# A change to a kernel

A Trainium2 kernel in raw Bass. Each change is traced through the code before it is run; then its result is given, and at the end why.

## The inputs

From the reference program:

~~~python
D_MODEL = 1024
BATCH = 1
SEQ = 512
DEPTH = 2
DEC_BATCH = 1
DEC_SEQ = 64
PAST_LEN = 1024
CHUNK = 64
MIX = D_MODEL
A_HEADS = 8
A_KV_HEADS = 2
A_HEAD_DIM = (MIX // 2) // A_HEADS
WINDOW = 128
WINDOW_CHUNKS = WINDOW // CHUNK
ROPE_THETA = 500000.0
ROPE_DIM = A_HEAD_DIM // 4
M_HEADS = 4
M_HEAD_DIM = (MIX // 2) // M_HEADS
D_FF = 4 * D_MODEL
NORM_EPS = 1e-6
NEG = -1e30
A_Q = A_HEADS * A_HEAD_DIM
A_KV = A_KV_HEADS * A_HEAD_DIM
M_W = M_HEADS * M_HEAD_DIM
IN_COLS = A_Q + 2 * A_KV + 4 * M_W + 2 * M_HEADS
kernel_name = 'hymba_mlstm_swa_sink_streaming_step'
_drawn_inputs = setup_inputs
def setup_inputs(seed: int = 0) -> dict:
    key = jax.random.key(seed)
    ks = jax.random.split(key, 20)
    f32 = jnp.float32
    nrm = lambda k, s: jax.random.normal(k, s, dtype=f32)
    gate_b = jnp.concatenate([
        0.1 * nrm(ks[9], (DEPTH, M_HEADS)),
        jnp.linspace(3.0, 6.0, M_HEADS, dtype=f32)[None, :] + 0.1 * nrm(ks[10], (DEPTH, M_HEADS))], axis=-1)
    return {
        'x_prompt': nrm(ks[0], (BATCH, SEQ, D_MODEL)),
        'x_sample': nrm(ks[1], (DEC_BATCH, DEC_SEQ, D_MODEL)),
        'cache_k': nrm(ks[2], (DEPTH, DEC_BATCH, WINDOW, A_KV_HEADS, A_HEAD_DIM)),
        'cache_v': nrm(ks[3], (DEPTH, DEC_BATCH, WINDOW, A_KV_HEADS, A_HEAD_DIM)),
        'state_C': 0.1 * nrm(ks[4], (DEPTH, DEC_BATCH, M_HEADS, M_HEAD_DIM, M_HEAD_DIM)),
        'state_n': 0.1 * nrm(ks[5], (DEPTH, DEC_BATCH, M_HEADS, M_HEAD_DIM)),
        'state_m': 0.5 * nrm(ks[6], (DEPTH, DEC_BATCH, M_HEADS)),
        'norm1_g': 1.0 + 0.02 * nrm(ks[7], (DEPTH, D_MODEL)),
        'w_in': nrm(ks[8], (DEPTH, D_MODEL, IN_COLS)) * D_MODEL ** -0.5,
        'gate_b': gate_b,
        'attn_sink': 0.5 * nrm(ks[11], (DEPTH, A_HEADS)),
        'mnorm_g': 1.0 + 0.02 * nrm(ks[12], (DEPTH, M_W)),
        'w_out': nrm(ks[13], (DEPTH, MIX, D_MODEL)) * MIX ** -0.5,
        'norm2_g': 1.0 + 0.02 * nrm(ks[14], (DEPTH, D_MODEL)),
        'w_up': nrm(ks[15], (DEPTH, D_MODEL, D_FF)) * D_MODEL ** -0.5,
        'w_down': nrm(ks[16], (DEPTH, D_FF, D_MODEL)) * D_FF ** -0.5,
        'final_g': 1.0 + 0.02 * nrm(ks[17], (D_MODEL,)),
    }
def setup_inputs(seed=0):
    import zlib
    import numpy as np
    out = dict(_drawn_inputs(seed))
    spreads = {}
    factors = {'attn_sink': 8.0, 'mnorm_g': 5.29, 'final_g': 8.245, 'norm2_g': 2.972}
    for name, (base, spread) in spreads.items():
        noise = np.random.default_rng([zlib.crc32(name.encode()), seed]).standard_normal(out[name].shape)
        drawn = base * np.exp(spread * noise) if base else spread * noise
        out[name] = __import__('jax').numpy.asarray(drawn.astype(out[name].dtype))
    for name, factor in factors.items():
        out[name] = (out[name] * factor).astype(out[name].dtype)
    return out
~~~

## The kernel

This version passes the check below. Parts that the changes do not touch are left out, as marked.

~~~python
from contextlib import ExitStack
import concourse.bass as bass
from concourse import mybir
F32 = mybir.dt.float32
F32R = mybir.dt.float32r
ALU = mybir.AluOpType
ACT = mybir.ActivationFunctionType
AX = mybir.AxisListType
P = 128
DM = 1024
KT = DM // P
SEQ, DEC = 512, 64
T = SEQ + DEC
HALF = T // 2
DEPTH = 2
L = 64
NC = T // L
SAMPLE = NC - 1
NP = (NC + 1) // 2
WIN = 128
AH, AG, AD = 8, 2, 64
AJ = AH // AG
MH, MD = 4, 128
AQ, AKV, MW = AH * AD, AG * AD, MH * MD
COL_K, COL_V = AQ, AQ + AKV
COL_MQ = AQ + 2 * AKV
COL_MK, COL_MV, COL_MO = COL_MQ + MW, COL_MQ + 2 * MW, COL_MQ + 3 * MW
# ... lines 28 to 31 left out
EPS = 1e-6
# ... lines 33 to 35 left out
E_TOP, E_LOW = 1e30, 1e-36
# ... lines 37 to 46 left out
UP = GROUPS * KT // 2
C_ID, C_ONE, C_COS, C_SIN = 0, 128, 256, 832
# ... lines 49 to 54 stand in the diff
    c[:, C_ID:C_ID + P] = np.eye(P)
    c[:, C_ONE:C_ONE + P] = 1.0
# ... lines 57 to 82 left out
def hymba_step(nc, inputs, outs):
# ... lines 84 to 86 left out
    with ExitStack() as ctx:
        def sem(name):
            return ctx.enter_context(nc.semaphore(name))
        base = (nc.sbuf_base + 63) // 64 * 64
        top = [base]
        def place(name, shape, dt=F32, where=None):
            size = 4
            for n in shape[1:]:
                size *= n
            off = top[0] if where is None else where
            if where is None:
                top[0] += (size + 31) // 32 * 32
                assert top[0] <= nc.sbuf_usable_end, (name, top[0] - nc.sbuf_usable_end)
            return nc.alloc_sbuf_tensor_at(name, shape, dt, offset=off)
# ... lines 101 to 108 left out
        xl_off = hh_off - KT * T * 4
# ... lines 110 to 124 left out
        tmp = [place(f"tmp{i}", [P, T]) for i in range(3)]
# ... lines 126 to 130 left out
        mix = place("mix", [P, 2, T], where=tmp_off)
        t2f = mix[:, :, :].rearrange("p a (b t) -> p (a b) t", b=2)
# ... lines 133 to 139 stand in the diff
        gains = place("gains", [P, 56])
# ... lines 141 to 147 stand in the diff
        vwin = place("vwin", [P, NC, P])
# ... lines 149 to 152 left out
        prob = place("prob", [P, AJ, 2 * P], where=tmp_off)
        pT2 = place("pT2", [P, AJ * P], where=tmp_off + AJ * 2 * P * 4)
# ... lines 155 to 169 stand in the diff
        s34 = place("s34", [P, 4, 2 * P], where=arena + 2 * 4 * P * 4)
        xn = [place("xn_a", [P, 4, T], where=hh_off), place("xn_b", [P, 4, T], where=hl_off)]
        def row(i, q=0):
            return z[32 * q:32 * q + MH, 8 + i, :]
# ... lines 174 to 176 left out
        bi_c = [small[0:MH, 24 + l:25 + l] for l in range(DEPTH)]
# ... lines 178 to 183 stand in the diff
        psum = ctx.enter_context(nc.psum_tensor("psum", [P, 8, 512], F32))
# ... lines 185 to 218 left out
        s_gt, s_gtd = sem("s_gt"), sem("s_gtd")
# ... lines 220 to 233 stand in the diff
        s_xg, s_yt, s_yed, s_yea = sem("s_xg"), sem("s_yt"), sem("s_yed"), sem("s_yea")
# ... lines 235 to 262 left out
        def gate_pieces(c, i):
            done = []
# ... lines 265 to 284 left out
        def rows(p):
            return L if p == NP - 1 else P
        def pair_cols(p):
            return slice(p * P, p * P + rows(p))
        def old_state(p):
            return 2 if p == NP - 1 else (p - 1) % 2
# ... lines 291 to 303 left out
        def _(sp):
# ... lines 305 to 315 left out
            for l in range(DEPTH):
                for p in range(S_MLP // 2 + 1):
# ... lines 318 to 322 left out
                    dst = stage[:, n % 2, :]
# ... lines 324 to 329 left out
                    elif p in (2, 3):
                        d5 = dst.rearrange("p (k q g c) -> p k q g c", k=KT, q=2, g=AG)
                        for q in range(2):
                            for g in range(AG):
                                col = g * AJ * AD + (2 * (p - 2) + q) * AD
                                sp.dma_start(d5[:, :, q, g, :], w_in[l, :, col:col + AD].rearrange(
                                    "(k p) c -> p k c", p=P)).then_inc(s_ld[n % 2], 16)
                    elif p < 12:
                        col = COL_K if p == 1 else (COL_MK, COL_MQ, COL_MO, COL_MV)[(p - 4) // 2] + (p % 2) * 2 * P
# ... lines 339 to 376 left out
        def _(pool):
            chain = [0]
            def link(ins):
                chain[0] += 1
                ins.then_inc(s_pool, 1)
                pool.wait_ge(s_pool, chain[0])
            def squares(n):
# ... lines 384 to 386 left out
                for k in range(tiles):
# ... lines 388 to 390 left out
                    else:
                        link(nc.gpsimd.tensor_tensor(sqr[:], x[:, k, :], x[:, k, :], ALU.mult))
                        last = nc.gpsimd.tensor_tensor(ssum[:], ssum[:], sqr[:], ALU.add)
# ... lines 394 to 408 stand in the diff
            chain = [0]
            def link(ins):
                chain[0] += 1
                ins.then_inc(s_act, 1)
                act.wait_ge(s_act, chain[0])
            A = nc.scalar.activation
            zf = z[:, :, :].rearrange("p a t -> p (a t)")
            def split(g):
# ... lines 417 to 423 left out
                if s == 0:
                    act.wait_ge(s_gz, 2)
                    A(w_hi[:, g % 2, :].rearrange("p (k a b) -> p k a b", k=KT, b=32)[:, :, 0:2, 0:MH],
                      gate_raw(n), ACT.Copy).then_inc(s_hi, 1)
                    return
                k = KT if s < S_WOA or s >= S_MLP else 4
                A(w_hi[:, g % 2, :].rearrange("p (k c) -> p k c", k=k),
                  stage[:, n % 2, :].rearrange("p (k q c) -> p k q c", k=k, q=2)[:, :, (s + 1) % 2, :],
                  ACT.Copy).then_inc(s_hi, 1)
# ... lines 433 to 484 left out
            for l in range(DEPTH):
# ... lines 486 to 513 left out
                A(vwin[:, 4:8, :], psum[:, 6, :].rearrange("p (n c) -> p n c", n=4), ACT.Copy).then_inc(s_seta, 1)
# ... lines 515 to 520 left out
                def fill(kind, c, i):
                    for s in slots_done(kind, c, i):
                        split(g0 + s + 2)
                        if S_MO <= s < S_MV:
                            act.wait_ge(s_evac, TILES * l + s + 1)
                            A(z[:, 12 + s - S_MO, :], z[:, 12 + s - S_MO, :], ACT.Exp, scale=-1.0).then_inc(s_moe, 1)
                fill("s", 0, 0)
                for c in range(NC):
# ... lines 529 to 532 left out
                    for j in range(AJ):
                        A(prob[:, j, 0:nk], psum[:, 4 + j // 2, (j % 2) * (WIN + L):(j % 2) * (WIN + L) + nk], ACT.Exp,
                          bias=att_s[:, 4 + j:5 + j], scale=A_SCALE, accum_out=att_s[:, 8 + j:9 + j])
                    act.wait_ge(s_sn, a + 1)
# ... lines 537 to 544 stand in the diff
                        act.wait_ge(s_g4, l + 1)
                        with nc.allow_non_contiguous_dma(reason="four values"):
                            act.dma_start(p_m[l].rearrange("b h -> h b"), g9[0:MH, NP - 2:NP - 1]).then_inc(s_kvo, 16)
                            act.dma_start(s_m[l].rearrange("b h -> h b"), g9[0:MH, NP - 1:NP]).then_inc(s_kvo, 16)
                    fill("a", c, 0)
                    act.wait_ge(s_T, a + 1)
                    if nk > L:
                        A(pT1[:], psum[:, 6, :], ACT.Copy).then_inc(s_pt1, 1)
                    fill("a", c, 1)
                    act.wait_ge(s_pv, a + 1)
                    A(hid_h[:, 0:AJ, c * L:(c + 1) * L], psum[:, 6, 0:AJ * L].rearrange("p (j q) -> p j q", j=AJ),
                      ACT.Copy).then_inc(s_aoh, 1)
                    fill("a", c, 2)
                ch = lambda b, p: psum[:, b, 0:MH * rows(p)].rearrange("p (h t) -> p h t", h=MH)
                tt = lambda buf, p: buf[:, 0:MH * rows(p)].rearrange("p (h t) -> p h t", h=MH)
                def scores_exp(p):
                    r = rows(p)
                    act.wait_ge(s_e, NP * l + p + 1)
                    A(eexp[0:r, :, 0:r], ch(5, p)[0:r], ACT.Exp).then_inc(s_ex, 1)
# ... lines 564 to 570 stand in the diff
                act.wait_ge(s_kvo, 16 * 6 * (l + 1))
                scores_exp(0)
                token_major(0, ktok, s_tk, s_kev)
                fill("a", NC, 0)
                fill("p", 0, 0)
# ... lines 576 to 600 stand in the diff
                fill("m", NP, 0)
                act.wait_ge(s_co, 2 * (l + 1))
                for w, (co, no) in enumerate(((p_C, p_n), (s_C, s_n))):
                    act.dma_start(co[l, 0].rearrange("h v k -> v h k"),
                                  cout[:, w, :].rearrange("p (h k) -> p h k", h=MH)).then_inc(s_cno, 16)
# ... lines 606 to 608 left out
                def up_hi_raw(g, pi):
                    act.wait_ge(*up_loaded(l, g, pi))
                    A(w_tile(w_hi, slot_m), raw_of(pi)[:, :, 0:P], ACT.Copy).then_inc(s_uh, 1)
                def up_hi_s21(u, n=3):
                    act.wait_ge(s_su, 4 * u + n)
                    A(w_tile(w_hi, slot_m + 1), s21[:].rearrange("p a k c -> p (a k) c"), ACT.Copy).then_inc(s_uh, 1)
                def up_hi_s34(u):
                    act.wait_ge(s_su, 4 * u + 4)
                    A(xh[:, 0:4, HALF:HALF + 2 * P], s34[:], ACT.Copy).then_inc(s_uh, 1)
                def up_hi_a22(pi):
                    A(w6_h[:], raw_of(pi)[:, 4:8, P:2 * P], ACT.Copy).then_inc(s_uh, 1)
                def down_hi(g, i):
                    act.wait_ge(*down_loaded(l, g, i))
                    A(w_tile(w_hi, slot_m + i), tile_raw(i), ACT.Copy).then_inc(s_hi, 1)
                def even_tile(u, pi):
# ... lines 624 to 626 left out
                    A(mix[:, 0, :], mix[:, 0, :], ACT.Square).then_inc(s_ev, 1)
                    act.wait_ge(s_ev, 2 * u + 2)
                    A(hid_h[:, 2 * pi, :], mix[:, 0, :], ACT.Copy).then_inc(s_hidh, 1)
# ... lines 630 to 767 left out
            def last_factor(half):
                lo, hi = ((0, 2), (2, 5))[half]
                part = lambda at: att_s[:, at + lo:at + hi]
# ... lines 771 to 776 left out
            def last_columns(t, n, bank):
                m = P if t < 4 else DEC
                act.wait_ge(s_yt, n)
                A(zf[0:m, t * DM + 512:(t + 1) * DM], psum[0:m, bank, :], ACT.Copy,
                  scale=att_s[0:m, t:t + 1]).then_inc(s_yea, 1)
# ... lines 782 to 800 left out
        def _(dve):
            chain = [0]
            def link(ins):
                chain[0] += 1
                ins.then_inc(s_dve, 1)
                dve.wait_ge(s_dve, chain[0])
            V = nc.vector
            f = lambda ap: ap.bitcast(F32)
            def split(g):
# ... lines 810 to 821 left out
                V.tensor_tensor(pick(w_lo), src, f(pick(w_hi)), ALU.subtract).then_inc(s_lo, 1)
            def norm_tile(n, k):
                dve.wait_ge(s_xh, KT * n + k + 1)
                V.scalar_tensor_tensor(xl[:, k, :], x[:, k, :], gain(n, k), f(xh[:, k, :]),
                                       ALU.mult, ALU.subtract).then_inc(s_xl, 1)
# ... lines 827 to 835 left out
            V.memset(eps_col, EPS).then_inc(s_gain, 1)
            V.memset(small[:, 1:2], 0.0).then_inc(s_fa, 2)
            V.memset(small[:, 2:3], 0.0).then_inc(s_fd, 2)
            V.memset(small[:, 3:4], 0.0).then_inc(s_fc, 2)
# ... lines 840 to 846 stand in the diff
            def copy_x(k):
# ... lines 848 to 894 left out
            for l in range(DEPTH):
# ... lines 896 to 911 left out
                def gates_scaled():
# ... lines 913 to 916 left out
                    else:
                        dve.wait_ge(s_tile, t0 + 1)
                        V.tensor_tensor(two(row(0)), a0[0:MH], two(rms[0:MH, :]), ALU.mult)
                        V.tensor_tensor(two(row(1, 1)), a0[32:32 + MH], two(rms[32:32 + MH, :]), ALU.mult).then_inc(s_evac, 1)
# ... lines 921 to 930 left out
                else:
# ... lines 932 to 937 stand in the diff
                for j in range(AJ):
                    rotary(l, S_AQ + j, qT[:, j, :])
                    split(g0 + S_AQ + j + 2)
                by_pair = lambda r: (r[:, 0:SEQ].rearrange("p (c t) -> p c t", c=NP - 1),
                                     r[:, SEQ:T].rearrange("p (c t) -> p c t", c=1))
                last_of = lambda v: v[:, :, v.shape[2] - 1:v.shape[2]]
                col = lambda i: tuple(g9[0:MH, 16 * i + a:16 * i + b].rearrange("p (c o) -> p c o", o=1)
# ... lines 945 to 959 left out
                def gates_exponents():
                    if l:
                        dve.wait_ge(s_kvo, 16 * 6 * l)
                    for m, big, b in zip(col(0), by_pair(row(6)), by_pair(row(2))):
                        ins = V.tensor_tensor(m, last_of(big), last_of(b), ALU.add)
                    link(ins)
# ... lines 966 to 973 stand in the diff
                    ins.then_inc(s_g2, 1)
                def gates_score_rows():
                    V.tensor_scalar(ncr[0:MH, :], row(6), -1.0, None, ALU.mult)
                    link(V.tensor_copy(acl[0:MH, 0:T], row(3)))
                    V.scalar_tensor_tensor(ncr[32:32 + MH, :], row(6), -1.0, f(ncr[0:MH, :]), ALU.mult, ALU.subtract)
# ... lines 979 to 989 stand in the diff
                                    ALU.mult).then_inc(s_g4, 1)
# ... lines 991 to 993 left out
                V.tensor_copy(cst[:, 2, :, 0:MD], psum[:, 5, :].rearrange("p (h v) -> p h v", h=MH))
# ... lines 995 to 1010 left out
                def fill(kind, c, i, early=True, late=True):
                    for s, m, whole in tiles_done(kind, c, i):
                        if not early:
                            pass
                        elif s < S_WOA:
                            tile = s - S_MK + (4 if S_MO <= s < S_MV else -4 if s >= S_MV else 0)
                            plain(s, z[:, tile, :], K_SCALE if s < S_MQ else None)
                        else:
                            add_x(t0 + tile_of(s) + m, 2 * (s - S_WOA) + m)
                        if whole and late:
                            split(g0 + s + 2)
                fill("s", 0, 0)
                for c in range(NC):
# ... lines 1024 to 1030 left out
                    V.scalar_tensor_tensor(att_s[:, 4:8], att_s[:, 0:4], -A_SCALE, nsink_c[l], ALU.mult, ALU.min).then_inc(s_neg, 1)
                    dve.wait_ge(s_neg, a + 1)
                    V.tensor_tensor(att_s[:, 12:16], att_s[:, 4:8], sink_c[l], ALU.add).then_inc(s_sn, 1)
# ... lines 1034 to 1049 left out
                    cs = slice(c * L, (c + 1) * L)
                    V.tensor_tensor(hid_l[:, 0:AJ, cs], psum[:, 6, 0:AJ * L].rearrange("p (j q) -> p j q", j=AJ),
# ... lines 1052 to 1060 stand in the diff
                tt = lambda buf, p: buf[:, 0:MH * rows(p)].rearrange("p (h t) -> p h t", h=MH)
                def weighted(p):
# ... lines 1063 to 1104 stand in the diff
                                    ALU.subtract).then_inc(s_hmd, 1)
                weighted(0)
                gate_of(NC, 0)
                fill("a", NC, 0)
                fill("p", 0, 0)
# ... lines 1110 to 1147 stand in the diff
                def up_lo_raw(u, pi, n=1):
                    dve.wait_ge(s_uh, 4 * u + n)
                    V.tensor_tensor(w_tile(w_lo, slot_m), raw_of(pi)[:, :, 0:P], f(w_tile(w_hi, slot_m)),
                                    ALU.subtract).then_inc(s_uw, 1)
                def up_lo_s21(u, n=2):
                    dve.wait_ge(s_uh, 4 * u + n)
                    V.tensor_tensor(w_tile(w_lo, slot_m + 1), s21[:].rearrange("p a k c -> p (a k) c"),
                                    f(w_tile(w_hi, slot_m + 1)), ALU.subtract).then_inc(s_uw, 1)
                def up_lo_s34(u, n=3):
                    dve.wait_ge(s_uh, 4 * u + n)
                    V.tensor_tensor(xl[:, 0:4, HALF:HALF + 2 * P], s34[:], f(xh[:, 0:4, HALF:HALF + 2 * P]),
                                    ALU.subtract).then_inc(s_uw, 1)
                def up_lo_a22(u, pi):
                    dve.wait_ge(s_uh, 4 * u + 4)
                    V.tensor_tensor(w6_l[:], raw_of(pi)[:, 4:8, P:2 * P], f(w6_h[:]), ALU.subtract).then_inc(s_uw, 1)
                def up_sums(g, pi, v, swapped=False):
# ... lines 1164 to 1171 left out
                    V.tensor_tensor(s1, a21, a22, ALU.add).then_inc(s_su, 1)
                    V.tensor_tensor(s3, a11, a21, ALU.add).then_inc(s_su, 1)
# ... lines 1174 to 1345 left out
            def last_factor(half):
                lo, hi = ((0, 2), (2, 5))[half]
                part = lambda at: att_s[:, at + lo:at + hi]
# ... lines 1349 to 1368 left out
        def _(pe):
            M = nc.tensor.matmul
            TR = nc.tensor.transpose
# ... lines 1372 to 1427 left out
            def fill(l, kind, c, i):
                for u in range(*fills[kind, c, i]):
                    unit(l, u)
# ... lines 1431 to 1457 left out
            for l in range(DEPTH):
# ... lines 1459 to 1487 left out
                for c in range(NC):
# ... lines 1489 to 1510 left out
                    old = nk // P * P
# ... lines 1512 to 1525 left out
                    if nk != WIN:
                        pe.wait_ge(s_pt2, n_pt2(l, c) + 1)
                        for g in range(AG):
                            ins = M(o4[g * AD:(g + 1) * AD], vwin[:, c, g * AD:(g + 1) * AD], of_group(pT2, g), start=not old, stop=True)
# ... lines 1530 to 1539 stand in the diff
                wide = lambda at, p: rconst[:, at:at + MH * P].rearrange("p (h t) -> p h t", h=MH)[:, :, 0:rows(p)]
                def scores(p):
# ... lines 1542 to 1563 stand in the diff
                token_major(0, 0, s_tk)
                fill(l, "a", NC, 0)
                fill(l, "p", 0, 0)
                pe.wait_ge(s_kev, NP * l + 1)
                pe.wait_ge(s_evac, TILES * l + S_WOA)
                token_major(0, 8, s_tv)
# ... lines 1570 to 1629 stand in the diff
                tile_m, slot_m, hid0 = TILES * l + S_MLP + 8, SLOTS * l + S_MLP, 8 * GROUPS * l
# ... lines 1631 to 1793 left out
    ins = [nc.dram_tensor(name, a.shape, F32, kind="ExternalInput").ap() for name, a in arrays.items()]
# ... lines 1795 to 1798 left out
~~~

## The check

Each version is built for the chip and then run in the instruction-level simulator with its race detector on. The run must end, and the outputs must be finite and agree with the reference within bounds. A version can fail by a data race, a semaphore race, a deadlock, NaN or inf, wrong values, a read of memory that it has not written, or a refusal by the build. The simulator fills memory that was never written with NaN and refuses most reads of bytes that still belong to an earlier tile.

## Change 1, to the kernel above

~~~diff
--- before.py
+++ after.py
@@ -49,6 +49,7 @@
 C_R = 1408
 R_SEL, R_ROW, R_NEG, R_ID = 0, 1024, 1536, 2048
 R_COLS = 2176
+R_BLOCK = 64 + 4
 def constants():
     import numpy as np
     c = np.zeros((P, C_R + R_COLS), np.float32)
@@ -133,7 +134,6 @@
         io = place("io", [P, 2 * P])
         ident, ones = io[:, 0:P], io[:, P:2 * P]
         rconst = place("rconst", [P, R_COLS], F32R)
-        bcr = place("bcr", [P, T], F32R)
         ncr = place("ncr", [P, T], F32R)
         acl = place("acl", [P, T + L], F32R)
         last_sq = place("last_sq", [P, T], where=xl_off)
@@ -141,7 +141,8 @@
         snap = place("snap", [P, 4, HALF], where=top[0])
         cst = place("cst", [P, 3, MH, MD + 1])
         g9 = place("g9", [P, 6 * 16])
-        gT = place("gT", [P, 2, NP * MH])
+        gT = place("gT", [P, NP, 3, MH])
+        gD = place("gD", [P, NP * MH])
         small = place("small", [P, 64])
         kout = place("kout", [P, 2, P])
         arena = top[0]
@@ -155,15 +156,12 @@
         end = top[0]
         top[0] = arena
         ktok = place("ktok", [P, MH, MD])
-        vtok = place("vtok", [P, MH, MD])
+        vtok = place("vtok", [P, MH, MD + 1])
         wsv = place("wsv", [P, MH, MD + 1])
         eexp = place("eexp", [P, MH, P])
         sw = place("sw", [P, MH, P], where=kT_off)
-        qw = place("qw", [P, MH, P], where=xl_off + 0 * MH * P * 4)
-        nq = place("nq", [P, MH, P], where=xl_off + 1 * MH * P * 4)
-        dsq = place("dsq", [P, MH, P], where=xl_off + 2 * MH * P * 4)
-        hsq = place("hsq", [P, MH, P], where=xl_off + 3 * MH * P * 4)
-        rstd = place("rstd", [P, MH, P], where=xl_off + 4 * MH * P * 4)
+        hx = place("hx", [P, MH, MD + 1], where=xl_off)
+        hs = place("hs", [P, MH, MD], where=xl_off + T * 4)
         top[0] = max(top[0], end)
         cout = place("cout", [P, 2, MH * MD], where=arena)
         s21 = place("s21", [P, 2, 4, P], where=arena)
@@ -178,6 +176,7 @@
         ms_c = [small[0:MH, 26 + l:27 + l] for l in range(DEPTH)]
         bf_c = [small[32:32 + MH, 24 + l:25 + l] for l in range(DEPTH)]
         att_s = small[:, 32:64]
+        h_sum, h_m2, h_rs, h_sq, h_den = (att_s[:, MH * i:MH * (i + 1)] for i in range(5))
         def gain(n, k):
             r = 2 * DEPTH if n == 2 * DEPTH else n // 2 + (DEPTH if n % 2 else 0)
             return gains[:, r * KT + k:r * KT + k + 1]
@@ -220,14 +219,13 @@
         s_sc, s_neg, s_sn, s_p, s_pn = sem("s_sc"), sem("s_neg"), sem("s_sn"), sem("s_p"), sem("s_pn")
         s_T, s_pt1, s_pt2, s_pv = sem("s_T"), sem("s_pt1"), sem("s_pt2"), sem("s_pv")
         s_aoh, s_ao = sem("s_aoh"), sem("s_ao")
-        s_dn = sem("s_dn")
         s_tv, s_vev, s_tk, s_kev, s_wv = sem("s_tv"), sem("s_vev"), sem("s_tk"), sem("s_kev"), sem("s_wv")
-        s_e, s_ex, s_swp, s_sw, s_nd = sem("s_e"), sem("s_ex"), sem("s_swp"), sem("s_sw"), sem("s_nd")
-        s_bc, s_qw, s_nq, s_nm = sem("s_bc"), sem("s_qw"), sem("s_nq"), sem("s_nm")
-        s_dsq, s_hsq, s_em, s_mx = sem("s_dsq"), sem("s_hsq"), sem("s_em"), sem("s_mx")
-        s_nu, s_nn, s_u, s_st = sem("s_nu"), sem("s_nn"), sem("s_u"), sem("s_st")
-        s_ssm, s_s2, s_rs, s_hm, s_hmh, s_hmd = (sem("s_ssm"), sem("s_s2"), sem("s_rs"), sem("s_hm"), sem("s_hmh"),
-                                                 sem("s_hmd"))
+        s_e, s_ex, s_swp, s_sw = sem("s_e"), sem("s_ex"), sem("s_swp"), sem("s_sw")
+        s_own, s_old, s_hx, s_sqh = sem("s_own"), sem("s_old"), sem("s_hx"), sem("s_sqh")
+        s_hs, s_back = sem("s_hs"), sem("s_back")
+        s_u, s_st = sem("s_u"), sem("s_st")
+        s_s2, s_rs, s_hm, s_hmh, s_hmd = sem("s_s2"), sem("s_rs"), sem("s_hm"), sem("s_hmh"), sem("s_hmd")
+        s_zclear = sem("s_zclear")
         s_ct, s_co = sem("s_ct"), sem("s_co")
         s_lsq = sem("s_lsq")
         s_lhalf, s_lx, s_xgh = sem("s_lhalf"), sem("s_lx"), sem("s_xgh")
@@ -394,15 +392,15 @@
                         if k < tiles - 1:
                             link(last)
                 last.then_inc(s_sum, 1)
+            nc.gpsimd.memset(z[:, 13, :], 0.0).then_inc(s_zclear, 1)
             for l in range(DEPTH):
                 for p in range(NP):
                     pool.wait_ge(s_vev, NP * l + p + 1)
                     if p:
                         pool.wait_ge(s_u, NP * l + p)
                     r = rows(p)
-                    w = gT[0:r, 0, p * MH:(p + 1) * MH].rearrange("p (h o) -> p h o", o=1)
-                    nc.gpsimd.tensor_copy(wsv[0:r, :, MD:MD + 1], w)
-                    nc.gpsimd.tensor_tensor(wsv[0:r, :, 0:MD], vtok[0:r], w.to_broadcast([r, MH, MD]), ALU.mult).then_inc(s_wv, 1)
+                    w = gT[0:r, p, 0, :].rearrange("p (h o) -> p h o", o=1)
+                    nc.gpsimd.tensor_tensor(wsv[0:r], vtok[0:r], w.to_broadcast([r, MH, MD + 1]), ALU.mult).then_inc(s_wv, 1)
                 squares(2 * l + 2)
         @block.scalar
         def _(act):
@@ -537,8 +535,8 @@
                     A(att_s[:, 16:16 + AJ], att_s[:, 12:12 + AJ], ACT.Exp).then_inc(s_p, 1)
                     if c == 3:
                         act.wait_ge(s_g2, l + 1)
-                        A(row(7), row(7), ACT.Exp)
-                        A(row(1, 2), row(1, 2), ACT.Exp, scale=-2.0)
+                        A(row(5, 1), row(5, 1), ACT.Exp)
+                        A(row(5, 2), row(5, 2), ACT.Exp, scale=-2.0)
                         A(row(5), row(5), ACT.Exp)
                         A(g9[0:MH, 32:32 + NP], g9[0:MH, 32:32 + NP], ACT.Exp).then_inc(s_g3, 1)
                     if c == 4:
@@ -564,7 +562,19 @@
                 def token_major(p, dst, arrived, done):
                     r = rows(p)
                     act.wait_ge(arrived, NP * l + p + 1)
-                    A(dst[0:r], psum[0:r, 7, :].rearrange("p (h d) -> p h d", h=MH), ACT.Copy).then_inc(done, 1)
+                    A(dst[0:r, :, 0:MD], psum[0:r, 7, :].rearrange("p (h d) -> p h d", h=MH), ACT.Copy).then_inc(done, 1)
+                def head_squares(p):
+                    r = rows(p)
+                    act.wait_ge(s_hx, NP * l + p + 1)
+                    for h in range(MH):
+                        ins = A(hs[0:r, h, :], hx[0:r, h, 0:MD], ACT.Square, accum_out=h_sum[0:r, h:h + 1])
+                    ins.then_inc(s_sqh, 1)
+                def head_factor(p):
+                    r = rows(p)
+                    act.wait_ge(s_s2, NP * l + p + 1)
+                    link(A(h_rs[0:r], h_m2[0:r], ACT.Ln))
+                    link(A(h_rs[0:r], h_rs[0:r], ACT.Exp, scale=-0.5))
+                    A(h_sq[0:r], h_rs[0:r], ACT.Square, scale=0.5 ** 0.5).then_inc(s_rs, 1)
                 def finish(p):
                     act.wait_ge(s_hm, NP * l + p + 1)
                     A(hid_h[:, MH:2 * MH, pair_cols(p)], tt(tmp[2], p), ACT.Copy).then_inc(s_hmh, 1)
@@ -576,25 +586,16 @@
                 token_major(0, vtok, s_tv, s_vev)
                 fill("p", 0, 1)
                 for p in range(NP):
-                    a, r = NP * l + p, rows(p)
                     if p:
                         finish(p - 1)
                     fill("m", p, 0)
-                    act.wait_ge(s_nm, a + 1)
-                    A(z[:, 4:8, pair_cols(p)], ch(6, p), ACT.Copy)
-                    A(hsq[:, :, 0:r], ch(6, p), ACT.Square).then_inc(s_hsq, 1)
-                    act.wait_ge(s_nd, a + 1)
-                    A(dsq[:, :, 0:r], ch(4, p), ACT.Square, scale=EPS ** 0.5).then_inc(s_dsq, 1)
+                    head_squares(p)
                     if p < NP - 1:
                         token_major(p + 1, vtok, s_tv, s_vev)
                     fill("m", p, 1)
+                    head_factor(p)
                     if p < NP - 1:
                         scores_exp(p + 1)
-                    act.wait_ge(s_s2, a + 1)
-                    link(A(rstd[:, :, 0:r], tt(tmp[0], p), ACT.Ln))
-                    link(A(rstd[:, :, 0:r], rstd[:, :, 0:r], ACT.Exp, scale=-0.5))
-                    A(tt(tmp[1], p), rstd[:, :, 0:r], ACT.Square, scale=0.5 ** 0.5).then_inc(s_rs, 1)
-                    if p < NP - 1:
                         token_major(p + 1, ktok, s_tk, s_kev)
                     fill("m", p, 2)
                 finish(NP - 1)
@@ -840,7 +841,7 @@
             V.memset(small[:, 4:5], 0.0).then_inc(s_c22, 1)
             V.memset(f(w_hi[:, 0, :]), 0.0).then_inc(s_gz, 1)
             V.memset(f(w_lo[:, 0, :]), 0.0).then_inc(s_gz, 1)
-            for b in (bcr, ncr, acl):
+            for b in (ncr, acl):
                 link(V.memset(f(b[:]), 0.0))
             dve.wait_ge(s_xT, 1)
             V.tensor_copy(x[:, :, SEQ:T], psum[:, 7, :].rearrange("p (k t) -> p k t", k=KT)).then_inc(s_xs, 1)
@@ -932,6 +933,7 @@
                     gates_scaled()
                 link(V.tensor_scalar(row(4, 1), row(1, 1), bf_c[l], 0.0, ALU.add, ALU.min))
                 V.tensor_scalar(row(0), row(0), bi_c[l], None, ALU.add)
+                dve.wait_ge(s_zclear, 1)
                 V.memset(row(5), 1.0).then_inc(s_gf, 1)
                 plain(S_AV, vT[:])
                 split(g0 + 4)
@@ -966,8 +968,8 @@
                     V.memset(g9[0:MH, 16:17], 0.0)
                     V.tensor_copy(g9[0:MH, 17:17 + NP - 2], g9[0:MH, 0:NP - 2])
                     link(V.tensor_copy(g9[0:MH, 16 + NP - 1:16 + NP], ms_c[l]))
-                    V.tensor_tensor(row(1, 2), row(2), row(6), ALU.add)
-                    for r7, r5, a, big, m, d in zip(by_pair(row(7)), by_pair(row(5)), by_pair(row(3)), by_pair(row(6)), col(1), col(2)):
+                    V.tensor_tensor(row(5, 2), row(2), row(6), ALU.add)
+                    for r7, r5, a, big, m, d in zip(by_pair(row(5, 1)), by_pair(row(5)), by_pair(row(3)), by_pair(row(6)), col(1), col(2)):
                         V.tensor_tensor(r7, m.to_broadcast(r7.shape), big, ALU.subtract)
                         V.tensor_tensor(r5, a, last_of(big).to_broadcast(r5.shape), ALU.subtract)
                         ins = V.tensor_tensor(d, m, last_of(big), ALU.subtract)
@@ -979,11 +981,8 @@
                     V.tensor_tensor(acl[32:32 + MH, 0:T], row(3), f(acl[0:MH, 0:T]), ALU.subtract)
                 def gates_parts():
                     dve.wait_ge(s_g3, l + 1)
-                    link(V.tensor_scalar(row(1, 2), row(1, 2), EPS, E_TOP, ALU.mult, ALU.min))
-                    link(V.tensor_scalar(bcr[64:64 + MH, :], row(1, 2), E_LOW, None, ALU.max))
-                    V.scalar_tensor_tensor(bcr[96:96 + MH, :], row(1, 2), E_LOW, f(bcr[64:64 + MH, :]), ALU.max, ALU.subtract)
-                    link(V.tensor_copy(bcr[0:MH, :], row(7)))
-                    V.tensor_tensor(bcr[32:32 + MH, :], row(7), f(bcr[0:MH, :]), ALU.subtract)
+                    link(V.tensor_scalar(row(5, 2), row(5, 2), EPS, E_TOP, ALU.mult, ALU.min))
+                    link(V.tensor_scalar(row(5, 2), row(5, 2), E_LOW, None, ALU.max))
                     V.tensor_tensor(g9[0:MH, 48:48 + MH * NP].rearrange("p (c h) -> p c h", c=NP),
                                     g9[0:MH, 32:32 + NP].rearrange("p (c o) -> p c o", o=1).to_broadcast([MH, NP, MH]),
                                     ident[0:MH, 0:MH].rearrange("p (o h) -> p o h", o=1).to_broadcast([MH, NP, MH]),
@@ -1052,9 +1051,12 @@
                                     f(hid_h[:, 0:AJ, cs]), ALU.subtract).then_inc(s_ao, 1)
                     if c == 4:
                         dve.wait_ge(s_gt, l + 1)
-                        V.tensor_copy(gT[:, 0, 0:(NP - 1) * MH], psum[:, 7, 0:(NP - 1) * MH])
-                        V.tensor_copy(gT[0:L, 0, (NP - 1) * MH:NP * MH], psum[0:L, 7, (NP - 1) * MH:NP * MH])
-                        V.tensor_copy(gT[:, 1, 0:NP * MH], psum[:, 7, 64:64 + NP * MH]).then_inc(s_gtd, 1)
+                        for q in range(3):
+                            V.tensor_copy(gT[:, 0:NP - 1, q, :], psum[:, 7, 0:(NP - 1) * R_BLOCK].rearrange(
+                                "p (n c) -> p n c", n=NP - 1)[:, :, 32 * q:32 * q + MH])
+                            V.tensor_copy(gT[0:L, NP - 1, q, :],
+                                          psum[0:L, 7, (NP - 1) * R_BLOCK + 32 * q:(NP - 1) * R_BLOCK + 32 * q + MH])
+                        V.tensor_copy(gD[:], psum[:, 7, 384:384 + NP * MH]).then_inc(s_gtd, 1)
                     fill("a", c, 2)
                     gate_of(c, 2)
                 ch = lambda b, p: psum[:, b, 0:MH * rows(p)].rearrange("p (h t) -> p h t", h=MH)
@@ -1063,42 +1065,56 @@
                     r = rows(p)
                     dve.wait_ge(s_swp, NP * l + p + 1)
                     dve.wait_ge(s_ex, NP * l + p + 1)
+                    if p == 0:
+                        V.memset(vtok[:, :, MD:MD + 1], 1.0)
                     V.tensor_tensor(sw[0:r, :, 0:r], ch(4, p)[0:r], eexp[0:r, :, 0:r], ALU.mult).then_inc(s_sw, 1)
-                def from_state(p):
-                    r = rows(p)
-                    dve.wait_ge(s_bc, (NP - 1) * l + p)
-                    V.tensor_tensor(qw[:, :, 0:r], z[:, 4:8, pair_cols(p)], ch(5, p), ALU.mult).then_inc(s_qw, 1)
-                    dve.wait_ge(s_qw, (NP - 1) * l + p)
-                    dve.wait_ge(s_st, NP * l + p)
-                    V.tensor_tensor(nq[:, :, 0:r], qw[:, :, 0:r], cst[:, old_state(p), :, MD:MD + 1].to_broadcast([P, MH, r]),
-                                    ALU.mult).then_inc(s_nq, 1)
-                def den_sum(p):
-                    r = rows(p)
-                    dve.wait_ge(s_nq, (NP - 1) * l + p)
-                    dve.wait_ge(s_sw, NP * l + p + 1)
-                    V.tensor_tensor(nq[0:r, :, 0:r], nq[0:r, :, 0:r], sw[0:r, :, 0:r], ALU.add).then_inc(s_dn, 1)
+                three = lambda bank, r: psum[0:r, bank, 0:3 * (MD + 1)].rearrange("p (h d) -> p h d", h=3)
                 def new_state(p):
+                    dve.wait_ge(s_u, NP * l + p + 1)
                     if p:
-                        dve.wait_ge(s_nm, NP * l + p)
                         dve.wait_ge(s_st, NP * l + p)
-                    for h in (MH - 1, 0, 1, 2):
-                        if h == MH - 1:
-                            dve.wait_ge(s_nu, NP * l + p + 1)
-                            new = psum[:, 4, 0:MD + 1]
-                        else:
-                            if h == 0:
-                                dve.wait_ge(s_u, NP * l + p + 1)
-                            new = psum[:, 7, h * (MD + 1):(h + 1) * (MD + 1)]
+                    for h in range(MH):
+                        new = psum[:, 4, h * (MD + 1):(h + 1) * (MD + 1)] if h < 3 else psum[:, 5, 2 * (MD + 1):3 * (MD + 1)]
                         if p == 0:
                             ins = V.tensor_copy(cst[:, 0, h], new)
                         else:
                             ins = V.scalar_tensor_tensor(cst[:, p % 2, h], cst[:, old_state(p), h],
-                                                         gT[:, 1, p * MH + h:p * MH + h + 1], new, ALU.mult, ALU.add)
-                        if h == MH - 1:
-                            ins.then_inc(s_nn, 1)
-                            if p:
-                                den_sum(p)
+                                                         gD[:, p * MH + h:p * MH + h + 1], new, ALU.mult, ALU.add)
                     ins.then_inc(s_st, 1)
+                def heads(p):
+                    r = rows(p)
+                    if p == 0:
+                        dve.wait_ge(s_own, NP * l + 1)
+                        V.tensor_copy(hx[0:r, 0:3], three(6, r))
+                        V.tensor_copy(hx[0:r, 3], psum[0:r, 5, 0:MD + 1]).then_inc(s_hx, 1)
+                    else:
+                        dve.wait_ge(s_old, (NP - 1) * l + p)
+                        for h in range(MH):
+                            own = psum[0:r, 6, h * (MD + 1):(h + 1) * (MD + 1)] if h < 3 else psum[0:r, 5, 0:MD + 1]
+                            old = (psum[0:r, 7, h * (MD + 1):(h + 1) * (MD + 1)] if h < 3
+                                   else psum[0:r, 5, MD + 1:2 * (MD + 1)])
+                            ins = V.scalar_tensor_tensor(hx[0:r, h], old, gT[0:r, p, 1, h:h + 1], own, ALU.mult, ALU.add)
+                        ins.then_inc(s_hx, 1)
+                def head_sums(p):
+                    r = rows(p)
+                    dve.wait_ge(s_hx, NP * l + p + 1)
+                    den = hx[0:r, :, MD]
+                    link(V.scalar_tensor_tensor(h_den[0:r], den, EPS, den, ALU.mult, ALU.mult))
+                    link(V.tensor_tensor(h_den[0:r], h_den[0:r], gT[0:r, p, 2, :], ALU.max))
+                    dve.wait_ge(s_sqh, NP * l + p + 1)
+                    V.scalar_tensor_tensor(h_m2[0:r], h_sum[0:r], 1.0 / MD, h_den[0:r], ALU.mult, ALU.add).then_inc(s_s2, 1)
+                def scaled(p):
+                    r = rows(p)
+                    dve.wait_ge(s_rs, NP * l + p + 1)
+                    dve.wait_ge(s_s2, NP * l + p + 1)
+                    link(V.scalar_tensor_tensor(h_sq[0:r], h_sq[0:r], -1.0, h_m2[0:r], ALU.mult, ALU.mult))
+                    link(V.scalar_tensor_tensor(h_rs[0:r], h_sq[0:r], 1.5, h_rs[0:r], ALU.add, ALU.mult))
+                    V.tensor_tensor(hs[0:r], hx[0:r, :, 0:MD],
+                                    h_rs[0:r].rearrange("p (h o) -> p h o", o=1).to_broadcast([r, MH, MD]),
+                                    ALU.mult).then_inc(s_hs, 1)
+                def gated(p):
+                    dve.wait_ge(s_back, NP * l + p + 1)
+                    V.tensor_tensor(tt(tmp[2], p), ch(7, p), z[:, 12:16, pair_cols(p)], ALU.mult).then_inc(s_hm, 1)
                 def low_part(p):
                     dve.wait_ge(s_hmh, NP * l + p + 1)
                     V.tensor_tensor(hid_l[:, MH:2 * MH, pair_cols(p)], tt(tmp[2], p), f(hid_h[:, MH:2 * MH, pair_cols(p)]),
@@ -1110,38 +1126,28 @@
                 fill("p", 0, 1)
                 gate_of(NC, 1)
                 for p in range(NP):
-                    a, r = NP * l + p, rows(p)
-                    if p:
-                        from_state(p)
                     new_state(p)
                     if p:
-                        fill("m", p - 1, 2)
+                        gated(p - 1)
+                    fill("m", p, 0)
+                    heads(p)
+                    if p:
                         low_part(p - 1)
-                    fill("m", p, 0)
-                    dve.wait_ge(s_dsq, a + 1)
-                    dve.wait_ge(s_em, a + 1)
-                    V.tensor_tensor(dsq[:, :, 0:r], dsq[:, :, 0:r], ch(5, p), ALU.max).then_inc(s_mx, 1)
+                    head_sums(p)
                     fill("m", p, 1)
-                    dve.wait_ge(s_ssm, a + 1)
-                    dve.wait_ge(s_mx, a + 1)
-                    m2, r2, hm, rs = tt(tmp[0], p), tt(tmp[1], p), tt(tmp[2], p), rstd[:, :, 0:r]
-                    V.scalar_tensor_tensor(m2, ch(6, p), 1.0 / MD, dsq[:, :, 0:r], ALU.mult, ALU.add).then_inc(s_s2, 1)
+                    scaled(p)
                     if p < NP - 1:
                         weighted(p + 1)
-                    else:
-                        fill("m", NP, 0, late=False)
-                    dve.wait_ge(s_rs, a + 1)
-                    link(V.scalar_tensor_tensor(r2, r2, -1.0, m2, ALU.mult, ALU.mult))
-                    link(V.scalar_tensor_tensor(rs, r2, 1.5, rs, ALU.add, ALU.mult))
-                    link(V.tensor_tensor(rs, rs, z[:, 12:16, pair_cols(p)], ALU.mult))
-                    V.tensor_tensor(hm, z[:, 4:8, pair_cols(p)], rs, ALU.mult).then_inc(s_hm, 1)
+                        fill("m", p, 2)
                 fill("m", NP - 1, 2)
-                low_part(NP - 1)
+                fill("m", NP, 0, late=False)
                 for w in range(2):
                     dve.wait_ge(s_ct, 2 * (l + 1))
-                    V.tensor_copy(cout[:, w, :], psum[:, 6 + w, :])
+                    V.tensor_copy(cout[:, w, :], psum[:, 6 - w, :])
                     V.tensor_copy(kout[0:MH, w, :], psum[0:MH, 4, w * P:(w + 1) * P]).then_inc(s_co, 1)
                 fill("m", NP, 0, early=False)
+                gated(NP - 1)
+                low_part(NP - 1)
                 tile_m, slot_m = t0 + S_MLP + 8, g0 + S_MLP
                 hid0 = 8 * GROUPS * l
                 bank_d, bank_c = 2 * (tile_m % 2), 2 * ((tile_m + 1) % 2)
@@ -1530,10 +1536,12 @@
                     ins.then_inc(s_pv, 1)
                     if c == 4:
                         pe.wait_ge(s_g4, l + 1)
+                        pe.wait_ge(s_zclear, 1)
                         for p in range(NP):
                             r = L if p == NP - 1 else P
-                            TR(psum[0:r, 7, p * MH:(p + 1) * MH], row(5)[:, p * P:p * P + r], ident[0:MH, 0:MH])
-                        M(psum[:, 7, 64:64 + NP * MH], ones[0:MH, :], g9[0:MH, 48:48 + NP * MH], start=True, stop=True).then_inc(s_gt, 1)
+                            TR(psum[0:r, 7, p * R_BLOCK:(p + 1) * R_BLOCK], z[0:R_BLOCK, 13, p * P:p * P + r],
+                               ident[0:R_BLOCK, 0:R_BLOCK])
+                        M(psum[:, 7, 384:384 + NP * MH], ones[0:MH, :], g9[0:MH, 48:48 + NP * MH], start=True, stop=True).then_inc(s_gt, 1)
                     fill(l, "a", c, 2)
                 sel = lambda i: rconst[:, R_SEL + i * P:R_SEL + (i + 1) * P]
                 head = lambda p, h: slice(h * rows(p), (h + 1) * rows(p))
@@ -1542,22 +1550,51 @@
                     r, cs = rows(p), pair_cols(p)
                     e5 = psum[:, 5, 0:MH * r].rearrange("p (h t) -> p h t", h=MH)
                     if p:
-                        pe.wait_ge(s_mx, NP * l + p)
+                        pe.wait_ge(s_st, NP * l + p)
+                    for h in range(MH):
+                        ins = M(psum[0:r, 4, head(p, h)], z[:, h, cs], z[:, 4 + h, cs], start=True, stop=True)
+                    ins.then_inc(s_swp, 1)
+                    if p:
+                        pe.wait_ge(s_hx, NP * l + p)
                     M(e5, rconst[:, R_ID:R_ID + P], wide(R_NEG, p), start=True, stop=False)
                     M(e5, acl[:, p * P:(p + 1) * P], wide(R_ROW, p), start=False, stop=False)
                     for h in range(MH):
                         ins = M(psum[:, 5, head(p, h)], sel(h), ncr[:, cs], start=False, stop=h == MH - 1)
                     ins.then_inc(s_e, 1)
-                    if p:
-                        pe.wait_ge(s_dsq, NP * l + p)
-                    for h in range(MH):
-                        ins = M(psum[0:r, 4, head(p, h)], z[:, h, cs], z[:, 4 + h, cs], start=True, stop=True)
-                    ins.then_inc(s_swp, 1)
                 def token_major(p, tile, signal):
                     r = rows(p)
                     for h in range(MH):
                         ins = TR(psum[0:r, 7, h * MD:(h + 1) * MD], z[:, tile + h, pair_cols(p)], ident)
                     ins.then_inc(signal, 1)
+                part = lambda r, bank, n: psum[0:r, bank, n * (MD + 1):(n + 1) * (MD + 1)]
+                def own_keys(p):
+                    a, r = NP * l + p, rows(p)
+                    pe.wait_ge(s_sw, a + 1)
+                    pe.wait_ge(s_vev, a + 1)
+                    for h in range(MH):
+                        ins = M(part(r, 6, h) if h < 3 else part(r, 5, 0), sw[0:r, h, 0:r], vtok[0:r, h], start=True, stop=True)
+                    ins.then_inc(s_own, 1)
+                def state_parts(p):
+                    a, r = NP * l + p, rows(p)
+                    pe.wait_ge(s_kev, a + 1)
+                    pe.wait_ge(s_wv, a + 1)
+                    for h in range(MH):
+                        ins = M(part(P, 4, h) if h < 3 else part(P, 5, 2), ktok[0:r, h], wsv[0:r, h], start=True, stop=True)
+                    ins.then_inc(s_u, 1)
+                def from_state(p):
+                    a, r = NP * l + p, rows(p)
+                    pe.wait_ge(s_hm, a)
+                    pe.wait_ge(s_st, a)
+                    for h in range(MH):
+                        ins = M(part(r, 7, h) if h < 3 else part(r, 5, 1), z[:, 4 + h, pair_cols(p)], cst[:, old_state(p), h],
+                                start=True, stop=True)
+                    ins.then_inc(s_old, 1)
+                def back(p):
+                    r = rows(p)
+                    pe.wait_ge(s_hs, NP * l + p + 1)
+                    for h in range(MH):
+                        ins = TR(psum[:, 7, head(p, h)], hs[0:r, h], ident[0:r, 0:r])
+                    ins.then_inc(s_back, 1)
                 pe.wait_ge(s_evac, TILES * l + S_MO)
                 pe.wait_ge(s_rcon, 1)
                 scores(0)
@@ -1570,60 +1607,30 @@
                 fill(l, "p", 0, 1)
                 pe.wait_ge(s_ao, NC * (l + 1))
                 for p in range(NP):
-                    a, r, cs = NP * l + p, rows(p), pair_cols(p)
-                    pe.wait_ge(s_ex, a + 1)
+                    a = NP * l + p
+                    own_keys(p)
+                    state_parts(p)
                     if p:
-                        for h in range(MH):
-                            ins = M(psum[:, 5, head(p, h)], sel(h), bcr[:, cs], start=True, stop=True)
-                        ins.then_inc(s_bc, 1)
-                    pe.wait_ge(s_sw, a + 1)
-                    pe.wait_ge(s_vev, a + 1)
-                    if p:
-                        pe.wait_ge(s_s2, a)
-                    for h in range(MH):
-                        ins = M(psum[:, 6, head(p, h)], vtok[0:r, h], sw[0:r, h, 0:r], start=h == 0, stop=p == 0 and h == MH - 1)
-                    if p == 0:
-                        ins.then_inc(s_nm, 1)
-                    pe.wait_ge(s_kev, a + 1)
-                    pe.wait_ge(s_wv, a + 1)
-                    M(psum[:, 4, 0:MD + 1], ktok[0:r, MH - 1], wsv[0:r, MH - 1], start=True, stop=True).then_inc(s_nu, 1)
-                    for h in range(MH - 1):
-                        ins = M(psum[:, 7, h * (MD + 1):(h + 1) * (MD + 1)], ktok[0:r, h], wsv[0:r, h], start=True, stop=True)
-                    ins.then_inc(s_u, 1)
+                        back(p - 1)
                     fill(l, "m", p, 0)
                     if p:
-                        pe.wait_ge(s_qw, (NP - 1) * l + p)
-                        pe.wait_ge(s_st, a)
-                        for h in range(MH):
-                            ins = M(psum[:, 6, head(p, h)], cst[:, old_state(p), h, 0:MD], qw[:, h, 0:r], start=False, stop=h == MH - 1)
-                        ins.then_inc(s_nm, 1)
-                    for h in range(MH):
-                        ins = M(psum[:, 5, head(p, h)], sel(MH + h), bcr[:, cs], start=True, stop=True)
-                    ins.then_inc(s_em, 1)
-                    if p:
-                        pe.wait_ge(s_dn, (NP - 1) * l + p)
-                    pe.wait_ge(s_nn, a + 1)
-                    den = nq[:, :, 0:r] if p else sw[0:r, :, 0:r]
-                    M(psum[:, 4, 0:MH * r].rearrange("p (h t) -> p h t", h=MH), ones[0:den.shape[0], :], den,
-                      start=True, stop=True).then_inc(s_nd, 1)
+                        from_state(p)
+                    fill(l, "m", p, 1)
                     if p < NP - 1:
-                        pe.wait_ge(s_st, a + 1)
+                        pe.wait_ge(s_hx, a + 1)
                         token_major(p + 1, 8, s_tv)
-                    fill(l, "m", p, 1)
-                    pe.wait_ge(s_hsq, a + 1)
-                    M(psum[:, 6, 0:MH * r].rearrange("p (h t) -> p h t", h=MH), ones, hsq[:, :, 0:r], start=True, stop=True).then_inc(s_ssm, 1)
-                    if p < NP - 1:
                         scores(p + 1)
                         pe.wait_ge(s_vev, a + 2)
                         token_major(p + 1, 0, s_tk)
                     fill(l, "m", p, 2)
                 fill(l, "m", NP, 0)
                 pe.wait_ge(s_st, NP * (l + 1))
-                pe.wait_ge(s_s2, NP * (l + 1))
+                pe.wait_ge(s_hx, NP * (l + 1))
                 for w in range(2):
                     for h in range(MH):
-                        TR(psum[:, 6 + w, h * P:(h + 1) * P], cst[:, 1 - w, h, 0:MD], ident)
+                        TR(psum[:, 6 - w, h * P:(h + 1) * P], cst[:, 1 - w, h, 0:MD], ident)
                     TR(psum[0:MH, 4, w * P:(w + 1) * P], cst[:, 1 - w, :, MD], ident).then_inc(s_ct, 1)
+                back(NP - 1)
                 wom_first(l)
                 for u in range(8 * S_WOM + 8, 8 * S_MLP):
                     unit(l, u)
~~~

### Trace

1. Hunks in order.
 - `R_BLOCK = 68`. `bcr` goes. `gT` becomes [P, 5, 3, 4] and `gD` is new.
 - `vtok` gets column MD. `hx`, `hs` replace `qw`, `nq`, `dsq`, `hsq`, `rstd` at `xl_off`. `h_*` are slices of `att_s`.
 - Semaphores are replaced: `s_own`, `s_old`, `s_hx`, `s_sqh`, `s_hs`, `s_back`, `s_zclear`.
 - Pool: memset of `z[:, 13, :]`, and one multiply of [r, 4, 129].
 - ACT: gate rows move to `row(5, 1)`, `row(5, 2)`; `head_squares` and `head_factor` are added; the p loop is reordered.
 - DVE: gate rows, the `gT` copies, `new_state`, `heads`, `head_sums`, `scaled`, `gated`, and a new loop and tail.
 - PE: a 68-row transpose into bank 7; `own_keys` (banks 6, 5), `state_parts` (4, 5), `from_state` (7, 5), `back` (7); final transposes in banks 6, 5 and 4.

2. Space and overlays. `hx` takes 4·129·4 = 2064 bytes and `hs` starts 2304 bytes on, so they are disjoint. `h_*` uses 20 of the 32 columns of `att_s`. Removing `bcr` frees 2304 bytes, more than the small growth. `snap` needs 4608 bytes over `cst`, which has 6192.

3. Gate transpose. `row(5, q)` is `z[32q:32q+4, 13]`, so `z[0:68, 13]` includes rows that no gate step writes. Are those NaN? The Pool memset covers all 128 partitions, and DVE and PE wait for `s_zclear` >= 1. In layer 1 those rows hold finite values. Blocks occupy columns 0 to 339, and the decay matmul starts at 384 and ends at 404 < 512. The copy takes 32q to 32q+4, with q = 2 ending at 68. This closes. Whether anything stages input in tile 13 before the memset stands in left-out lines.

4. `vtok[:, :, MD]`. `weighted(0)` memsets it on DVE ahead of `sw`. `own_keys(0)` waits for `s_sw`, so PE is ordered. Pool waits for `s_vev`, which follows `s_tv`, which follows PE's wait for `s_evac` >= TILES·l + S_WOA. The DVE evacuations that reach that count stand partly in `fill("a", NC, 0)`, after `weighted(0)`. The split of tiles among fills is in left-out lines, so this is a modest risk only.

5. Maths. `own_keys` gives [t, 129] from `sw` [s, t] and `vtok` [s, 129]. `from_state` gives [t, 129] from q in `z[:, 4+h]` and `cst`. `heads` adds old·`gT[.., 1, h]` to own. `h_m2` is sum/128 + max(EPS·den², row 2), the same normalisation as before. The Newton step is (1.5 − 0.5·rs²·m2)·rs. `back` returns [d, t], and `gated` multiplies by `z[:, 12:16]`. No wrong value appears.

6. Banks, p = 1. Bank 5 holds own at 0, old at 129 and state at 258. Can `from_state(1)` write bank 5 while `new_state(1)` reads it? `pe.wait_ge(s_hm, a)` with a = 1 needs `gated(0)`, which stands after `new_state(1)` on DVE. Closed. `heads(1)` waits for `s_old`. `scores(2)` writes bank 4 after `s_st`, and bank 5 after `s_hx`. At p = 4, `old_state` is 2 and `new_state(4)` writes slot 0; its last reader, `from_state(3)`, was waited for through `s_old` in `heads(3)`.

7. `hs` is scratch for ACT's squares, the result of `scaled` and the source of `back`. For p = 1, `head_squares(1)` needs `s_hx` = 2, so `from_state(1)` is done, which PE issued after `back(0)`. The Trainium skill's TensorE page has matmuls start and complete in program order, so `back(0)` has finished reading.

8. Middle trip for circular waits, p = 1. ACT `finish(0)` needs `s_hm` 1; DVE gives it after `new_state(1)`, needing `s_u` 2 from `state_parts(1)`. That needs `s_kev` 2 and `s_vev` 2, which ACT gave in iteration 0. `gated(0)` needs `s_back` 1 from `back(0)`, which needs `s_hs` 1 from `scaled(0)`. No cycle.

9. Last trip and tail. DVE order after the loop: `fill("m", NP - 1, 2)`, `fill("m", NP, 0, late=False)`, the wait for `s_ct` and the copies, `fill("m", NP, 0, early=False)`, then `gated(NP - 1)` and `low_part(NP - 1)`. ACT order: `fill("m", 4, 2)`, `finish(NP - 1)`, `fill("m", NP, 0)`, the wait for `s_co`.
 Can DVE's late fill run before `gated(4)`? For every whole tile it does `split(g0 + s + 2)`, whose body ends in `V.tensor_tensor(pick(w_lo), src, f(pick(w_hi)), ALU.subtract)`. The high part of that slot is written by ACT's own `split(g0 + s + 2)` with `.then_inc(s_hi, 1)`. DVE's wait for it is in left-out lines, but the subtraction cannot be correct without it.
 ACT's split for a slot finished in `("m", NP, 0)` comes from its `fill("m", NP, 0)`, after `finish(NP - 1)`. `finish` begins with `act.wait_ge(s_hm, NP * l + p + 1)`: in layer 0, `s_hm` >= 5. The fifth increment is by `gated(4)`, after DVE's late fill.

10. The cycle in layer 0: DVE waits for the high half of slot s + 2; ACT holds that behind `s_hm` = 5; `s_hm` stands at 4 until DVE passes its split. In the earlier version DVE incremented `s_hm` for p = 4 inside the loop, before the late fill, so ACT could get through. Holding `late` back until after that increment fits exactly this dependence.

11. Is the late list empty? `tiles_done("m", NP, 0)` is left out. The two calls, early and late, exist to separate the work of whole tiles there. PE's `fill(l, "m", NP, 0)` is the last fill before `wom_first(l)`, and the explicit units resume at `8 * S_WOM + 8`. So this fill plausibly ends on slot S_WOM − 1, making that slot whole and calling for split S_WOM + 1. PE cannot break the cycle: `back(4)` only needs `s_hs` and gives `s_back`, which DVE has not reached.

12. Final `s_ct` part: `TR` into `6 - w` gives banks 6 and 5, read as `6 - w`, after `s_hx` 5 and `s_st` 5. That matches.

13. Weighing. Bank and buffer orders close. The Pool read of `vtok`'s ones column and the early memset depend on unseen lines. The tail cycle holds on every schedule, provided the last fill finishes one slot, and it would be met in layer 0. The forecast is that ACT stops in `finish(4)` and DVE in the split.

Verdict before the run: it deadlocks (chance of passing: 14 in 100).

### Result

The version was refused by the build.

~~~text
AssertionError: scalar_tensor_tensor: in0 and in1 cannot both be in PSUM; an instruction reads at most one non-scalar input from PSUM (copy one to SBUF first)
  line 1803, in kernel: hymba_step(nc, ins, outs)
  line 801, in hymba_step: @block.vector
  line 1133, in _: heads(p)
  line 1096, in heads: ins = V.scalar_tensor_tensor(hx[0:r, h], old, gT[0:r, p, 1, h:h + 1], own, ALU.mult, ALU.add)
~~~

## Trying a fix

The build refuses `scalar_tensor_tensor` because both `in0` and `in1` are in PSUM. The message's line 1133 is the call `heads(p)` and line 1096 is the instruction in it. With `p` at least 1 and `h` = 0, `old` is `psum[0:r, 7, 0:MD + 1]` and `own` is `psum[0:r, 6, 0:MD + 1]`. With `h` = 3 both are in bank 5. The change set this off by adding two separate products on DVE, because the factor of `old` is now one value per token. One repair is to bring one product to SBUF and wait for that write before the add reads it. `hx` is the natural place: the branch for `p == 0` already copies the own part there. The copies stay behind `s_old`, so they do not read bank 5 while `from_state` writes it. The other printed DVE instructions of the change, in `weighted`, `new_state` and `gated`, each have only one tensor input in PSUM.

~~~diff
--- before.py
+++ after.py
@@ -1090,9 +1090,10 @@
                     else:
                         dve.wait_ge(s_old, (NP - 1) * l + p)
+                        V.tensor_copy(hx[0:r, 0:3], three(6, r))
+                        link(V.tensor_copy(hx[0:r, 3], psum[0:r, 5, 0:MD + 1]))
                         for h in range(MH):
-                            own = psum[0:r, 6, h * (MD + 1):(h + 1) * (MD + 1)] if h < 3 else psum[0:r, 5, 0:MD + 1]
                             old = (psum[0:r, 7, h * (MD + 1):(h + 1) * (MD + 1)] if h < 3
                                    else psum[0:r, 5, MD + 1:2 * (MD + 1)])
-                            ins = V.scalar_tensor_tensor(hx[0:r, h], old, gT[0:r, p, 1, h:h + 1], own, ALU.mult, ALU.add)
+                            ins = V.scalar_tensor_tensor(hx[0:r, h], old, gT[0:r, p, 1, h:h + 1], hx[0:r, h], ALU.mult, ALU.add)
                         ins.then_inc(s_hx, 1)
                 def head_sums(p):
~~~

Each add now reads `old` from PSUM and `hx` from SBUF, and `link` orders the copies before it. No space is added, and `s_hx` still rises once per `p`. Readers of the previous `hx` have finished, since `gated(p - 1)` waited for `s_back`. The refusal should go. The hidden risk is the tail cycle of trace steps 9 to 11: ACT in `finish(NP - 1)`, DVE in its late fill before `gated(NP - 1)`. It rests on left-out lines but is likely, and weighs heavily. Chance of passing: 14 in 100.

The patched version deadlocked.

~~~text
DeadlockException: Deadlock detected!
simulate(): machine quiescent with 53 timeline(s) still parked — deadlock:
  core 0 I-14189: parked on SemWait { wait: SyncWait { sync_type: semaphore, id: 114, ant_name: Some("s_lo"), wait_mode: sem_ge_reg, wait_value: None, wait_reg: Some("SP_tmp_162") }, receive_overhead_ns: 0 }
  core 0 I-3473: parked on SemWait { wait: SyncWait { sync_type: semaphore, id: 113, ant_name: Some("s_hi"), wait_mode: sem_ge_imm, wait_value: Some(29), wait_reg: None }, receive_overhead_ns: 7 }
  core 0 I-3475: parked on DeviceAcquire { device: Engine { engine: DVE, component: WAIT_STAGE }, role: OTHER, parts: DeviceParts { mask: 65535, mode: 0 } }
  core 0 I-3477: parked on DeviceAcquire { device: Engine { engine: DVE, component: WAIT_STAGE }, role: OTHER, parts: DeviceParts { mask: 65535, mode: 0 } }
[cut]
~~~

### A second try, on top of the first

The first fault is gone: the build passes, and the cycle that trace steps 9 to 11 found, which the refusal hid, now shows. The message, which is cut, has I-3473 parked on `s_hi` >= 29, with I-3475 and I-3477 parked behind it on the DVE wait stage; I-14189 waits on `s_lo` with an `SP_tmp` register. The count 29 is likely slot 28's high half, that is `split(g0 + s + 2)` for `s` = 26 in layer 0, in DVE's `fill("m", NP, 0, early=False)`. ACT splits that slot in its own `fill("m", NP, 0)`, behind `finish(NP - 1)`, which needs `s_hm` >= 5. Only `gated(4)` gives the fifth, and the change put it after the late fill. One repair is to give that increment first, so `gated` and `low_part` move ahead. The `s_ct` copies may stay first, as PE needs only `s_st` and `s_hx` there.

~~~diff
--- before.py
+++ after.py
@@ -1147,7 +1147,7 @@
                     V.tensor_copy(cout[:, w, :], psum[:, 6 - w, :])
                     V.tensor_copy(kout[0:MH, w, :], psum[0:MH, 4, w * P:(w + 1) * P]).then_inc(s_co, 1)
-                fill("m", NP, 0, early=False)
                 gated(NP - 1)
                 low_part(NP - 1)
+                fill("m", NP, 0, early=False)
                 tile_m, slot_m = t0 + S_MLP + 8, g0 + S_MLP
                 hid0 = 8 * GROUPS * l
~~~

`gated(4)` needs `s_back` 5 from `back(4)`, which PE issues after its `s_ct` transposes and which needs `s_hs` 5 from the loop. ACT then passes `finish(4)`, gives `s_hmh` for `low_part(4)` and splits the slot that DVE waits for. No count, buffer or bank changes. The remaining risk is a race or wrong value that the stop hid, for instance around the ones column of `vtok` or the overlays. That is a moderate risk. Chance of passing: 68 in 100.

The patched version passed the check.

The run confirms both patches together. The first alone deadlocked, the second alone was not run, and the patched version was not run on a chip. They cure both faults and keep the change. The price is two more copies for each `p` of at least 1; they stand behind `s_old`, as the refused read of `own` did. The tail could perhaps also be mended on ACT, with `fill("m", NP, 0)` before `finish(NP - 1)`; that was not run and rests on left-out lines. The first try says that the factor of `old` "is now one value per token", but `row(7)` held one value per token before as well. What changed is that the factor is applied after the product, as a per-partition scalar. The second try's slot and `s` rest on left-out lines. Its "PE needs only `s_st` and `s_hx` there" omits `fill(l, "m", NP, 0)`, which PE issues first.

## Why change 1 failed

The deciding rule is that a Vector instruction takes at most one tensor input from PSUM; the message states it, and so does the Trainium skill's PSUM page. Pointer scalars do not count, so the gate factor was never at issue. Before the change, `from_state` multiplied `z` by one bank, and `new_state` added one PSUM input to `cst`.

The second fault has its own rule: an engine must not wait for work that another engine holds behind a signal which the first gives only later in its program order. Before the change, DVE incremented `s_hm` inside the loop for every pair, ahead of the late fill.

On a chip. The build refuses this version, so no program exists and nothing reaches a chip.

The trace in hindsight. Step 5 missed the first fault. Its mathematics holds, but it read "`heads` adds old·`gT[.., 1, h]` to own" without asking whether the instruction is legal. Step 6 placed these operands in PSUM banks, but considered only who writes and reads them when. The definitions of `own` and `old` settled the refusal before any schedule mattered, so the verdict and the forecast in step 13 named the wrong first failure.

Steps 9 and 10 named a real cycle in the tail, and step 11 rightly expected the late list not to be empty. The first try's run met the deadlock once the build accepted the kernel. The patched version, which issues `gated(NP - 1)` and `low_part(NP - 1)` before DVE's late fill, passed. The worry about the ones column of `vtok` in steps 4 and 13 showed no fault in that run.

When a change adds or alters a Vector instruction with two tensor inputs, resolve each tensor input to its memory and count the PSUM ones, leaving out pointer scalars and the inputs of the match pairs that the PSUM page exempts, before tracing semaphores; more than one is refused.
